# A change to a kernel

A Trainium2 kernel in raw Bass. Each change is traced through the code before it is run; then its result is given, and at the end why.

## The inputs

From the reference program:

~~~python
D_MODEL = 1024
BATCH = 1
SEQ = 1024
DEPTH = 1
CTX_LEN = 256
GRID_W = 64
N_MOD = 9
EPS = 1e-6
D_FF = 2816
ATTN_HEADS = 8
ATTN_KV_HEADS = 2
HEAD_DIM = 64
ROPE_AXIS_DIM = HEAD_DIM // 2
ROPE_THETA = 10000.0
BLOCK_Q = 128
GLA_HEADS = 4
GLA_DK = 64
GLA_DV = 128
GLA_RANK = 16
GLA_GATE_NORM = 16.0
GLA_CHUNK = 64
ATTN_Q_W = ATTN_HEADS * HEAD_DIM
ATTN_KV_W = ATTN_KV_HEADS * HEAD_DIM
GLA_K_W = GLA_HEADS * GLA_DK
GLA_V_W = GLA_HEADS * GLA_DV
N_BRANCH = 2
IN_SIZES = (ATTN_Q_W, ATTN_KV_W, ATTN_KV_W, GLA_K_W, GLA_K_W, GLA_V_W, GLA_V_W, 2 * GLA_RANK, N_BRANCH * D_MODEL)
IN_SPLITS = tuple(int(v) for v in np.cumsum(IN_SIZES)[:-1])
IN_WIDTH = int(sum(IN_SIZES))
kernel_name = "hybrid_gqa_gla_macaron_dit_layer"
_drawn_inputs = setup_inputs
def setup_inputs(seed: int = 0) -> dict:
    key = jax.random.key(seed)
    ks = jax.random.split(key, 19)
    def nrm(k, shape, scale):
        return jax.random.normal(k, shape, jnp.float32) * scale
    D = D_MODEL
    return {
        "x": nrm(ks[0], (BATCH, SEQ, D), 1.0),
        "c": nrm(ks[1], (BATCH, D), 1.0),
        "ctx": nrm(ks[2], (BATCH, CTX_LEN, D), 1.0),
        "c_ctx": nrm(ks[3], (D,), 1.0),
        "w_mod": nrm(ks[4], (DEPTH, D, N_MOD * D), 0.5 * D ** -0.5),
        "b_mod": nrm(ks[5], (DEPTH, N_MOD * D), 0.02),
        "g_norm": 1.0 + nrm(ks[6], (DEPTH, 3, D), 0.02),
        "w_ffn_up": nrm(ks[7], (DEPTH, 2, D, 2 * D_FF), D ** -0.5),
        "w_ffn_down": nrm(ks[8], (DEPTH, 2, D_FF, D), D_FF ** -0.5),
        "w_in": nrm(ks[9], (DEPTH, D, IN_WIDTH), D ** -0.5),
        "g_q": 1.0 + nrm(ks[10], (DEPTH, HEAD_DIM), 0.02),
        "g_k": 1.0 + nrm(ks[11], (DEPTH, HEAD_DIM), 0.02),
        "w_decay": nrm(ks[12], (DEPTH, 2, GLA_RANK, GLA_K_W), GLA_RANK ** -0.5),
        "b_decay": nrm(ks[13], (DEPTH, 2, GLA_K_W), 0.1),
        "g_gla": 1.0 + nrm(ks[14], (DEPTH, GLA_DV), 0.02),
        "w_branch": nrm(ks[15], (DEPTH, N_BRANCH, ATTN_Q_W, D), ATTN_Q_W ** -0.5),
        "b_gate": nrm(ks[16], (DEPTH, N_BRANCH * D), 0.1),
        "w_out": nrm(ks[17], (DEPTH, D, D), D ** -0.5),
        "g_final": 1.0 + nrm(ks[18], (D,), 0.02),
    }
def setup_inputs(seed=0):
    import zlib
    import numpy as np
    out = dict(_drawn_inputs(seed))
    spreads = {}
    factors = {'ctx': 5.422,
     'c_ctx': 4.585,
     'b_mod': 3.422,
     'g_norm': 8.0,
     'g_q': 8.0,
     'g_k': 8.0,
     'w_decay': 2.808,
     'b_decay': 8.0,
     'g_gla': 8.0,
     'b_gate': 8.0,
     'g_final': 2.904}
    for name, (base, spread) in spreads.items():
        noise = np.random.default_rng([zlib.crc32(name.encode()), seed]).standard_normal(out[name].shape)
        drawn = base * np.exp(spread * noise) if base else spread * noise
        out[name] = __import__('jax').numpy.asarray(drawn.astype(out[name].dtype))
    for name, factor in factors.items():
        out[name] = (out[name] * factor).astype(out[name].dtype)
    return out
~~~

## The kernel

This version passes the check below. Parts that the changes do not touch are left out, as marked.

~~~python
from contextlib import ExitStack
import concourse.bass as bass
from concourse import mybir
import numpy as np
F32 = mybir.dt.float32
F32R = mybir.dt.float32r
I32 = mybir.dt.int32
ALU = mybir.AluOpType
ACT = mybir.ActivationFunctionType
AX_X = mybir.AxisListType.X
P = 128
D = 1024
KT = D // P
SEQ = 1024
CTX = 256
TOK = SEQ + CTX
# ... lines 17 to 19 left out
GLA_HEADS, DK, DV = 4, 64, 128
# ... lines 21 to 26 left out
ALL = LAT + [(1024, 256)]
C_Q, C_K, C_V = 0, 512, 640
C_GQ, C_GK, C_GV, C_GZ, C_LOW, C_GATE = 768, 1024, 1280, 1792, 2304, 2336
A_BMOD, A_GNORM, A_GFINAL, A_BGATE, A_C = 0, 72, 96, 104, 120
# ... lines 31 to 33 left out
K_ID, K_ONES, K_BLK, K_PERM, K_MASK = 0, 1, 2, 3, 4
N_CONST = K_MASK + N_LEVELS
PANEL0 = 2
CHUNK = 128
N_CHUNKS = TOK // CHUNK
LAT_CHUNKS = SEQ // CHUNK
def shape_constants():
# ... lines 41 to 46 left out
    for n in range(N_LEVELS):
        half = CHUNK >> (n + 1)
        same = i[:, None] // (2 * half) == i[None, :] // (2 * half)
        other = (i[:, None] // half) != (i[None, :] // half)
        c[:, K_MASK + n] = same & other
    return c.reshape(P, N_CONST * P)
def rope_tables():
    axis = HD // 2
    freqs = np.float32(ROPE_THETA) ** (-np.arange(0, axis, 2, dtype=np.float32) / np.float32(axis))
    t = np.arange(SEQ)
# ... lines 57 to 62 left out
def build(nc, x, c, ctx_in, c_ctx, w_mod, b_mod, g_norm, w_ffn_up, w_ffn_down, w_in, g_q, g_k,
# ... lines 64 to 66 left out
    def at(name, kb, shape, dt=F32):
        return nc.alloc_sbuf_tensor_at(name, [P, *shape], dt, offset=base + int(kb * 1024))
    def sem(name):
        return stack.enter_context(nc.semaphore(name))
# ... lines 71 to 77 stand in the diff
    silu_a = at("silu_a", 164, [3, 512])
    prod = at("prod", 170, [2, 512])
    sq = at("sq", 174, [2, 512])
    rstd = at("rstd", 178, [TOK])
    cols_a, cols_b = at("cols_a", 183, [P]), at("cols_b", 183.5, [16])
    modv = at("modv", 184, [72, 2])
    coef = at("coef", 184.75, [3, KT, 2])
    gates = at("gates", 185, [3, KT, 2])
    silu_c = at("silu_c", 185.25, [KT, 2])
# ... lines 87 to 89 left out
    y_rows = at("y_rows", 104, [2, D])
    h1 = at("h1", 40, [KT, SEQ])
    n1h, n1l = at("n1h", 0, [KT, SEQ], F32R), at("n1l", 72, [KT, SEQ], F32R)
    hidh1, hidl1 = at("hidh1", 120, [2, SEQ], F32R), at("hidl1", 128, [2, SEQ], F32R)
    y_fin = at("y_fin", 0, [KT, SEQ])
    ident = cst[:, K_ID, :]
    ones = cst[:, K_ONES, :]
    psum = stack.enter_context(nc.psum_tensor("psum", [P, 8 * 512], F32))
    ps = [psum[:, 512 * i:512 * (i + 1)] for i in range(8)]
# ... lines 99 to 102 left out
    const_loaded = sem("const_loaded")
    rows_loaded = [sem(f"rows_loaded{i}") for i in range(TOK // P)]
    cols_ready = sem("cols_ready")
    cols_copied = sem("cols_copied")
# ... lines 107 to 119 stand in the diff
        dve.wait_ge(panel_used, 2 * q + par - 1)
        nc.vector.tensor_copy(wh[:, par, 0:n], raw[:, par, 0:n]).then_inc(panel_split, 1)
        dve.wait_ge(panel_split, 4 * q + 2 * par + 1)
        nc.vector.tensor_tensor(wl[:, par, 0:n], raw[:, par, 0:n], wh[:, par, 0:n].bitcast(F32),
                                ALU.subtract).then_inc(panel_split, 1)
    def pn(p):
        return (p // 2, p % 2)
# ... lines 127 to 130 left out
    def wait_panel(pe, p):
        q, par = p
        pe.wait_ge(panel_split, 4 * q + 2 * par + 2)
    def three(pe, o, hi_w, lo_w, hi_x, lo_x, first, last):
# ... lines 135 to 140 stand in the diff
            (vec_a[A_BMOD:A_BMOD + 72, :], rows(b_mod[0])),
            (vec_a[A_GNORM:A_GNORM + 24, :], g_norm[0].rearrange("i (r c) -> (i r) c", c=P)),
            (vec_a[A_GFINAL:A_GFINAL + 8, :], rows(g_final)),
            (vec_a[A_BGATE:A_BGATE + 16, :], rows(b_gate[0])),
# ... lines 145 to 151 left out
        sp.dma_start(cst[:, :, :], consts.rearrange("p (n c) -> p n c", c=P)).then_inc(const_loaded, 16)
        for dst, src in vec:
            sp.dma_start(dst, src).then_inc(vec_loaded, 16)
        for i in range(TOK // P):
# ... lines 156 to 165 stand in the diff
        pe.wait_ge(vec_loaded, 16 * N_VEC_DMA)
        pe.transpose(ps[7][:, 0:P], vec_a[:, :], ident).then_inc(cols_ready, 1)
        pe.transpose(ps[7][:, P:P + B_ROWS], vec_b[0:B_ROWS, :], ident[0:B_ROWS, 0:B_ROWS]).then_inc(cols_ready, 1)
        for i in range(TOK // P):
            pe.wait_ge(rows_loaded[i], 16)
            for q in range(2):
                u = 2 * i + q
                if u >= 6:
                    pe.wait_ge(turn_evac_s if q else turn_evac_v, (u - 6) // 2 + 1)
                for k in range(4):
                    mm = pe.transpose(ps[u % 6][:, k * P:(k + 1) * P],
                                      x_rows[:, i, (4 * q + k) * P:(4 * q + k + 1) * P], ident)
# ... lines 178 to 192 stand in the diff
            nc_copy(u, h0[:, 4 * q:4 * q + 4, i * P:(i + 1) * P],
                    ps[u % 6][:, :].rearrange("p (k t) -> p k t", k=4)).then_inc(done, 1)
    def load_act(act):
        act.wait_ge(cols_copied, 2)
        nc.scalar.activation(silu_c[:, :, 0], cols_a[:, A_C:A_C + 8], ACT.Silu).then_inc(silu_c_done, 1)
        nc.scalar.activation(silu_c[:, :, 1], cols_b[:, B_CCTX:B_CCTX + 8], ACT.Silu).then_inc(silu_c_done, 1)
# ... lines 199 to 201 left out
        turn_evac(copy, 1, turn_evac_s)
    def load_dve(dve):
        dve.wait_ge(cols_ready, 2)
        nc.vector.tensor_copy(cols_a[:, :], ps[7][:, 0:P]).then_inc(cols_copied, 1)
        nc.vector.tensor_copy(cols_b[:, 0:B_ROWS], ps[7][:, P:P + B_ROWS]).then_inc(cols_copied, 1)
        def copy(u, o, i):
            dve.wait_ge(turned, u + 1)
# ... lines 209 to 229 stand in the diff
        scaled, plain_done, hi_done, lo_done = sem("scaled"), sem("plain_done"), sem("hi_done"), sem("lo_done")
        def __init__(self, c0, i, h, hi, lo, chunks, final=None):
            self.i, self.h, self.hi, self.lo, self.chunks, self.final = i, h, hi, lo, chunks, final
            self.c0, self.u0 = c0, KT * c0
        def normed(self, eng, c):
            eng.wait_ge(self.lo_done, self.u0 + KT * (c + 1))
        def act(self, act, ready):
# ... lines 237 to 246 left out
            for c, (t0, w) in enumerate(self.chunks):
# ... lines 248 to 253 left out
                s = 1 if t0 >= SEQ else 0
                for k in range(KT):
                    u = c * KT + k
                    a, b = coef[:, self.i, k, s:s + 1], modv[:, 8 * 3 * self.i + k, s:s + 1]
                    act.wait_ge(self.scaled, self.u0 + u + 1)
                    if u >= 2:
                        act.wait_ge(self.lo_done, self.u0 + u - 1)
                    nc.scalar.activation(norm_f[:, u % 2, 0:w], norm_t[:, u % 2, 0:w], ACT.Identity,
# ... lines 262 to 275 stand in the diff
                t0, w = self.chunks[c]
                dve.wait_ge(self.hi_done, self.u0 + u + 1)
                nc.vector.tensor_tensor(self.lo[:, k, t0:t0 + w], norm_f[:, u % 2, 0:w],
                                        self.hi[:, k, t0:t0 + w].bitcast(F32), ALU.subtract)\
                    .then_inc(self.lo_done, 1)
            for c, (t0, w) in enumerate(self.chunks):
                dve.wait_ge(self.sq_used, self.u0 + KT * (c + 1))
                nc.vector.tensor_scalar(rstd[:, t0:t0 + w], ps[c][:, 0:w], 1.0 / D, EPS, ALU.mult, ALU.add)\
                    .then_inc(self.ms_done, 1)
                dve.wait_ge(self.root_done, self.c0 + c + 1)
                nc.vector.reciprocal(rstd[:, t0:t0 + w], rstd[:, t0:t0 + w]).then_inc(self.rstd_done, 1)
                dve.wait_ge(self.rstd_done, self.c0 + c + 1)
                for k in range(KT):
                    u = c * KT + k
                    if self.final is not None:
                        nc.vector.scalar_tensor_tensor(self.final[:, k, t0:t0 + w], self.h[:, k, t0:t0 + w],
                                                       cols_a[:, A_GFINAL + k:A_GFINAL + k + 1],
                                                       rstd[:, t0:t0 + w], ALU.mult, ALU.mult)\
                            .then_inc(self.scaled, 1)
                        continue
                    nc.vector.tensor_tensor(norm_t[:, u % 2, 0:w], self.h[:, k, t0:t0 + w], rstd[:, t0:t0 + w],
# ... lines 297 to 302 stand in the diff
        GROUPS = D_FF // 256
        def __init__(self, tag, f, gate_i, h, norm, hid_hi, hid_lo, chunks, panel0):
            self.f, self.gate_i, self.h, self.norm = f, gate_i, h, norm
            self.hh, self.hl, self.chunks, self.panel0 = hid_hi, hid_lo, chunks, panel0
# ... lines 307 to 312 left out
            self.end_panel = panel0 + 6 * self.GROUPS
# ... lines 314 to 317 left out
        def panel(self, g, j):
            return (3 * g + (self.panel0 + j) // 2, (self.panel0 + j) % 2)
        def slot(self, j):
            return (self.panel0 + j) % 2
# ... lines 322 to 333 left out
        def pe(self, pe):
            C = len(self.chunks)
            def body(g, last):
                for j in range(4):
                    t, half = j // 2, j % 2
                    wait_panel(pe, self.panel(g, j))
                    for c, (t0, w) in enumerate(self.chunks):
                        if j == 0:
                            self.norm.normed(pe, c)
                        pe.wait_ge(self.b_free if half else self.a_free, g * (2 * C) + (t * C + c + 1))
                        o = ps[c + 3 * half][:, 0:w]
                        for k in range(KT):
                            mm = three(pe, o, wh[:, self.slot(j), k * P:(k + 1) * P],
                                       wl[:, self.slot(j), k * P:(k + 1) * P],
                                       self.norm.hi[:, k, t0:t0 + w], self.norm.lo[:, k, t0:t0 + w],
                                       k == 0, k == KT - 1)
                        mm.then_inc(self.up_done if c < C - 1 else panel_used, 1)
                for j in range(4, 6):
                    wait_panel(pe, self.panel(g, j))
                    for n in range(4):
                        for c, (t0, w) in enumerate(self.chunks):
                            i = ((j - 4) * 4 + n) * C + c
                            if j == 4 and n == 0:
                                pe.wait_ge(self.hid_done, g * (4 * C) + 2 * (C + c) + 2)
                            pe.wait_ge(self.down_free, g * (8 * C) + (i + 1))
                            o = ps[6 + i % 2][:, 0:w]
                            for k in range(2):
                                cols = slice(k * 512 + n * P, k * 512 + (n + 1) * P)
                                mm = three(pe, o, wh[:, self.slot(j), cols], wl[:, self.slot(j), cols],
                                           self.hh[:, k, t0:t0 + w], self.hl[:, k, t0:t0 + w], k == 0, k == 1)
                            mm.then_inc(self.down_done if not (n == 3 and c == C - 1) else panel_used, 1)
            self.run(pe, body)
        def wait_up(self, eng, g, t, half, c):
            C = len(self.chunks)
            if c < C - 1:
                eng.wait_ge(self.up_done, g * (4 * (C - 1)) + ((2 * t + half) * (C - 1) + c + 1))
            else:
                eng.wait_ge(panel_used, g * 6 + (self.panel0 + 2 * t + half + 1))
# ... lines 372 to 378 left out
                        act.wait_ge(self.b_free, g * (2 * C) + (t * C + c + 1))
                        nc.scalar.activation(silu_a[:, c, 0:w], ps[c][:, 0:w], ACT.Silu).then_inc(self.a_free, 1)
            self.run(act, body)
        def dve(self, dve):
# ... lines 383 to 389 stand in the diff
                    self.wait_up(dve, g, t, 1, c)
                    dve.wait_ge(self.a_free, g * (2 * C) + (u + C + 1))
                    nc.vector.tensor_tensor(prod[:, c % 2, 0:w], silu_a[:, c, 0:w], ps[3 + c][:, 0:w],
                                            ALU.mult).then_inc(self.b_free, 1)
                    dve.wait_ge(self.b_free, g * (2 * C) + (u + C + 1))
                    nc.vector.tensor_copy(self.hh[:, t, t0:t0 + w], prod[:, c % 2, 0:w]).then_inc(self.hid_done, 1)
                    dve.wait_ge(self.hid_done, g * (4 * C) + (2 * u + 1))
                    nc.vector.tensor_tensor(self.hl[:, t, t0:t0 + w], prod[:, c % 2, 0:w],
                                            self.hh[:, t, t0:t0 + w].bitcast(F32), ALU.subtract)\
                        .then_inc(self.hid_done, 1)
            def residual(g, j):
                for n in range(4):
                    for c, (t0, w) in enumerate(self.chunks):
                        i = ((j - 4) * 4 + n) * C + c
                        if n == 3 and c == C - 1:
                            dve.wait_ge(panel_used, g * 6 + (self.panel0 + j + 1))
                        else:
                            dve.wait_ge(self.down_done, g * (8 * C - 2) + (i - (j - 4) + 1))
                        s = 1 if t0 >= SEQ else 0
                        k = (j - 4) * 4 + n
                        hk = self.h[:, k, t0:t0 + w]
                        nc.vector.scalar_tensor_tensor(hk, ps[6 + i % 2][:, 0:w], gates[:, self.gate_i, k, s:s + 1],
                                                       hk, ALU.mult, ALU.add).then_inc(self.down_free, 1)
            def body(g, last):
                for j in range(6):
                    if not (last and j == 5):
                        split_panel(dve, self.panel(g, j + 1))
                    if j in (1, 3):
                        hidden(g, j // 2)
                    if j >= 4:
                        if j == 4:
                            dve.wait_ge(self.down_free, g * (8 * C) + 2)
                        residual(g, j)
            self.run(dve, body)
        def wait_end(self, eng):
            eng.wait_ge(self.down_free, 2 + 8 * len(self.chunks) * self.GROUPS)
    def result_pe(pe, ready):
        for i in range(SEQ // P):
            ready(pe, i)
            for q in range(2):
# ... lines 430 to 432 left out
                for k in range(4):
                    mm = pe.transpose(ps[2 + u % 6][:, k * P:(k + 1) * P],
                                      y_fin[:, 4 * q + k, i * P:(i + 1) * P], ident)
                mm.then_inc(fin_turned, 1)
    def result_copy(eng, q, copy, done):
        for i in range(SEQ // P):
# ... lines 439 to 443 left out
    def result_sp(sp):
        for i in range(SEQ // P):
# ... lines 446 to 448 left out
        for b in range(2):
            sp.wait_ge(out_stored[b], 16 * (SEQ // P // 2))
    gk_f, gv_f = at("gk_f", 0, [2, TOK]), at("gv_f", 10, [4, TOK])
    k_f, v_f = at("k_f", 30, [TOK]), at("v_f", 35, [TOK])
    q_f = at("q_f", 120, [4, SEQ])
    gq_f, low_f = at("gq_f", 193, [2, SEQ]), at("low_f", 201, [TOK])
# ... lines 455 to 466 left out
    gla_o = at("gla_o", 10, [GLA_HEADS, SEQ])
# ... lines 468 to 471 left out
    gz_s = at("gz_s", 80, [GLA_HEADS, SEQ])
    gla_n = at("gla_n", 164, [2, 512])
    glah, glal = at("glah", 40, [GLA_HEADS, SEQ], F32R), at("glal", 56, [GLA_HEADS, SEQ], F32R)
    rope_t = at("rope_t", 164, [2, SEQ])
# ... lines 476 to 479 left out
    qs = at("qs", 72, [HEADS, SEQ], F32R)
# ... lines 481 to 489 left out
    ah, al = at("ah", 104, [4, SEQ], F32R), at("al", 120, [4, SEQ], F32R)
    merge_gate = at("merge_gate", 164, [2, 2, SEQ])
    ma, mb = at("ma", 193, [2, 512]), at("mb", 197, [2, 512])
    mh, ml = at("mh", 0, [KT, SEQ], F32R), at("ml", 72, [KT, SEQ], F32R)
    h_dram = nc.dram_tensor("h_saved", (P, KT, SEQ), F32, kind="Internal").ap()
    gate_dram = nc.dram_tensor("gates_saved", (20, P, SEQ), F32, kind="Internal").ap()
# ... lines 496 to 503 left out
    win += [(C_GATE + i * P, P, LAT, 4 + i) for i in range(16)]
    win_units = [(i, c) for i, (_, _, chunks, _) in enumerate(win) for c in range(len(chunks))]
    win_done, win_evac = sem("win_done"), sem("win_evac")
# ... lines 507 to 519 stand in the diff
            p = panel0 + i
            wait_panel(pe, pn(p))
            for c, (t0, w) in enumerate(chunks):
                if i == 0:
# ... lines 524 to 526 left out
                for k in range(KT):
                    cols = slice(k * m, (k + 1) * m)
                    mm = three(pe, ps[u % 8][0:m, 0:w], wh[:, p % 2, cols], wl[:, p % 2, cols],
                               norm.hi[:, k, t0:t0 + w], norm.lo[:, k, t0:t0 + w], k == 0, k == KT - 1)
                mm.then_inc(win_done if c < len(chunks) - 1 else panel_used, 1)
                u += 1
    def win_act(act, panel0):
        act.wait_ge(h_saved, 16)
        inner, kept = 0, sum(len(ch) for _, _, ch, _ in win[:N_KEPT])
        for u, (i, c) in enumerate(win_units):
# ... lines 537 to 541 left out
            else:
                act.wait_ge(panel_used, panel0 + i + 1)
# ... lines 544 to 552 left out
            else:
                b = A_BGATE + target - 4
                nc.scalar.activation(staged[:, n % 4, :], src, ACT.Sigmoid, bias=cols_a[:, b:b + 1])\
                    .then_inc(win_evac, 1)
            act.wait_ge(win_evac, u + 1)
# ... lines 558 to 564 stand in the diff
    g_logit, g_min, g_la = sem("g_logit"), sem("g_min"), sem("g_la")
    g_scan = sem("g_scan")
    g_last, g_elast, g_diff, g_dexp, g_kk = sem("g_last"), sem("g_elast"), sem("g_diff"), sem("g_dexp"), sem("g_kk")
    g_vt, g_vcopy = sem("g_vt"), sem("g_vcopy")
# ... lines 569 to 582 left out
    def gla_state_pe(pe, n_win_units):
        pe.wait_ge(win_evac, n_win_units)
        for ch in range(N_CHUNKS):
            if ch >= 2:
                pe.wait_ge(g_vcopy, ch - 1)
            for j in range(4):
                mm = pe.transpose(ps[4 + ch % 2][:, j * P:(j + 1) * P], gv_f[:, j, ch * P:(ch + 1) * P], ident)
            mm.then_inc(g_vt, 1)
# ... lines 591 to 597 left out
        for s, (d, ch, _, _) in enumerate(steps):
# ... lines 599 to 601 left out
            for t in range(2):
                mm = pe.transpose(ps[s % 2][:, t * P:(t + 1) * P], kk[:, 2 * d + t, ch * P:(ch + 1) * P], ident)
            mm.then_inc(g_kt, 1)
# ... lines 605 to 608 left out
            for hd in (0, 2, 1, 3):
                r = DK * (hd % 2)
                mm = pe.matmul(ps[2 + 2 * (s % 2) + hd % 2][r:r + DK, (hd // 2) * P:(hd // 2 + 1) * P],
                               ktok[:, s % 2, hd * DK:(hd + 1) * DK], vtok[:, ch, hd * DV:(hd + 1) * DV],
                               start=(hd < 2), stop=True, skip_group_check=True)
            mm.then_inc(g_ds, 1)
# ... lines 615 to 640 left out
    def gla_state_dve(dve):
        nc.vector.memset(wdec[0:2 * RANK, :], 0.0).then_inc(dec_zero, 1)
        for u, (j, c) in enumerate(dec_units):
# ... lines 644 to 646 left out
            nc.vector.tensor_scalar(lsb[:, u % 2, 0:w], ps[u % 2][:, 0:w], b, 0.0, ALU.add, ALU.min)\
# ... lines 648 to 653 left out
        for j in range(4):
            for ch in range(N_CHUNKS):
# ... lines 656 to 660 left out
                nc.vector.tensor_tensor_scan(o, ones, i, 0.0, ALU.mult, ALU.add).then_inc(g_scan, 1)
# ... lines 662 to 666 left out
        def decayed_keys(j):
            dve.wait_ge(g_dexp, j + 1)
            nc.vector.tensor_tensor(kk[:, j, :], dexp[:, j % 2, :], gk_f[:, j % 2, :], ALU.mult).then_inc(g_kk, 1)
        for j in range(4):
# ... lines 671 to 673 left out
            nc.vector.tensor_tensor(dexp[:, j % 2, :].rearrange("p (n t) -> p n t", t=P), v,
                                    last[:, j, :].unsqueeze(2).to_broadcast([P, N_CHUNKS, P]),
# ... lines 676 to 680 left out
        for s, (d, ch, src, dst) in enumerate(steps):
# ... lines 682 to 684 left out
            for t in range(2):
                for par in range(2):
# ... lines 687 to 691 left out
                    else:
                        nc.vector.scalar_tensor_tensor(states[r, d, dst, t, :], states[r, d, src, t, :],
                                                       elast[r, 2 * d + t, ch:ch + 1], ds, ALU.mult, ALU.add)\
# ... lines 695 to 702 left out
    def gla_intra_pe(pe):
        for hf in range(2):
            for lv in range(N_SCORES):
# ... lines 706 to 711 left out
                for cc in range(4):
                    for hd in range(GLA_HEADS):
# ... lines 714 to 718 left out
                        mm = pe.matmul(ps[bank_of(par, cc)][:, col:col + P], w, qc[r, t, tok],
                                       start=True, stop=True)
                mm.then_inc(g_sc, 1)
# ... lines 722 to 725 left out
            for cc in range(4):
                ch = 4 * hf + cc
                for hd in range(GLA_HEADS):
# ... lines 729 to 732 left out
                    for d in range(2):
                        mm = pe.matmul(o, states[r, d, ch, t, :], qdec[r, d, t, cc * P:(cc + 1) * P],
                                       start=False, stop=(d == 1))
            mm.then_inc(g_oz, 1)
# ... lines 737 to 750 left out
    def gla_intra_dve(dve):
        dve.wait_ge(g_state, len(steps))
        for hf in range(2):
# ... lines 754 to 756 left out
            nc.vector.tensor_scalar(qc[:, :, :], gq_f[:, :, tok], 2 * DK ** -0.5, None, ALU.mult).then_inc(g_qk, 2)
            for d in range(2):
                dve.wait_ge(g_qde, 2 * hf + d + 1)
                nc.vector.scalar_tensor_tensor(qdec[:, d, :, :], gq_f[:, :, tok], DK ** -0.5, qdec[:, d, :, :],
                                               ALU.mult, ALU.mult).then_inc(g_qd, 1)
            def differences(lv):
# ... lines 763 to 766 left out
                for t in range(2):
# ... lines 768 to 775 left out
                    fref = fl[:, :, s - 1:s].to_broadcast([P, n, s])
                    bref = br[:, :, 0:1].to_broadcast([P, n, s])
# ... lines 778 to 781 left out
            def products(lv):
# ... lines 783 to 785 left out
                nc.vector.scalar_tensor_tensor(qc[:, :, :], gq_f[:, :, tok], DK ** -0.5, eq[:, :, :],
                                               ALU.mult, ALU.mult).then_inc(g_qk, 1)
                nc.vector.tensor_tensor(kc[:, :, :], gk_f[:, :, tok], ek[:, :, :], ALU.mult).then_inc(g_qk, 1)
            def take(lv):
                g = hf * N_SCORES + lv
                dve.wait_ge(g_sc, g + 1)
                for b in range(4):
# ... lines 793 to 799 left out
                    else:
                        dve.wait_ge(g_pred, 4 * g + b - 3)
                        m = cst[:, K_MASK + lv - 1:K_MASK + lv, :].bitcast(I32).to_broadcast([P, 4, P])
# ... lines 803 to 818 left out
        sem(n) for n in ("z_loaded", "o_sq", "o_ss", "o_ms", "o_root", "o_inv", "o_norm", "o_gate", "o_hi", "o_lo"))
# ... lines 820 to 845 left out
    def gla_out_dve(dve):
        def stat(u):
# ... lines 848 to 850 left out
            nc.vector.tensor_scalar(eq[:, u % 2, :], ps[u % 2][:, :], 1.0 / DV, EPS, ALU.mult, ALU.add)\
# ... lines 852 to 854 left out
        for u, (hd, c) in enumerate(o_units):
# ... lines 856 to 863 left out
            nc.vector.scalar_tensor_tensor(gla_n[:, 0, :], gla_o[:, hd, t], cols_b[:, B_GGLA:B_GGLA + 1],
                                           ek[:, u % 2, :], ALU.mult, ALU.mult).then_inc(o_norm, 1)
            dve.wait_ge(o_norm, u + 1)
            nc.vector.tensor_tensor(gla_n[:, 1, :], gla_n[:, 0, :], gz_s[:, hd, t], ALU.mult).then_inc(o_gate, 1)
# ... lines 868 to 874 left out
        sem(n) for n in ("rope_loaded", "k_sq", "k_ss", "k_ms", "k_root", "k_inv", "k_norm", "k_perm", "k_a", "k_b",
                         "k_rot", "k_hi", "k_lo"))
# ... lines 877 to 898 left out
    def qk_pe(pe):
        pe.wait_ge(o_ms, 8)
        for n in range(3):
            for b in range(4 if n < 2 else 2):
                kt = 4 * n + b
                mm = pe.transpose(ps[4 + n][:, b * P:(b + 1) * P], v_f[:, kt * P:(kt + 1) * P], ident)
            mm.then_inc(v_turned, 1)
# ... lines 906 to 924 left out
    def qk_dve(dve):
# ... lines 926 to 934 left out
        def stat(u):
            w = ALL[qk_units[u][2]][1]
            dve.wait_ge(k_ss, u + 1)
            nc.vector.tensor_scalar(qk_r[:, u % 2, 0:w], ps[u % 2][:, 0:w], 1.0 / HD, EPS, ALU.mult, ALU.add)\
# ... lines 939 to 944 left out
        for u, unit in enumerate(qk_units):
# ... lines 946 to 953 left out
            nc.vector.scalar_tensor_tensor(qn[:, u % 2, 0:w], src, g, qk_r[:, u % 2, 0:w], ALU.mult, ALU.mult)\
                .then_inc(k_norm, 1)
            dve.wait_ge(k_norm, u + 1)
            if c < 2:
                perms += 1
                nc.vector.tensor_tensor(rot[:, u % 2, 0:w], qn[:, u % 2, 0:w], rope_t[:, 0, t0:t0 + w], ALU.mult)\
                    .then_inc(k_a, 1)
                dve.wait_ge(k_perm, perms)
                nc.vector.tensor_tensor(rot_b[:, u % 2, 0:w], ps[2 + u % 2][:, 0:w], rope_t[:, 1, t0:t0 + w],
                                        ALU.mult).then_inc(k_b, 1)
                dve.wait_ge(k_a, perms)
                dve.wait_ge(k_b, u + 1)
                nc.vector.tensor_tensor(rot[:, u % 2, 0:w], rot[:, u % 2, 0:w], rot_b[:, u % 2, 0:w], ALU.add)\
# ... lines 967 to 971 left out
            for half in range(2):
                own = slice(HD * half, HD * half + HD)
                other = slice(HD * (1 - half), HD * (1 - half) + HD)
                r = rot[own, u % 2, 0:w]
                if kind == "q":
                    hd = 2 * t + half
# ... lines 978 to 983 left out
                else:
                    nc.vector.tensor_copy(kh[own, half, t0:t0 + w], r).then_inc(k_hi, 1)
                    nc.vector.tensor_copy(kh[other, half, t0:t0 + w], r).then_inc(k_hi, 1)
                    hi_n += 2
                    dve.wait_ge(k_hi, hi_n)
                    for o in (own, other):
                        nc.vector.tensor_tensor(kl[o, half, t0:t0 + w], r, kh[own, half, t0:t0 + w].bitcast(F32),
# ... lines 991 to 994 left out
        sem(n) for n in ("s_lat", "s_ctx", "mx_done", "nm_done", "exp_lat", "exp_ctx", "rt_done", "ri_done", "dg_done"))
    t_done, p_hi, p_lo, pv_done = (sem(n) for n in ("t_done", "p_hi", "p_lo", "pv_done"))
    ot_done, os_done, a_hi, a_lo = (sem(n) for n in ("ot_done", "os_done", "a_hi", "a_lo"))
    Q_BLOCKS = SEQ // P
    N_STEP = HEADS * Q_BLOCKS
# ... lines 1000 to 1002 left out
    K_TILES = TOK // P
    def latent_scores(i):
        return psum[:, SEQ * (i % 2):SEQ * (i % 2 + 1)]
# ... lines 1006 to 1009 left out
    def att_pe(pe):
        pe.wait_ge(k_lo, N_K_LO)
        pe.wait_ge(v_lo, 3)
        def score(i, context):
# ... lines 1014 to 1019 left out
            for t0, w in ALL[2:] if context else LAT:
# ... lines 1021 to 1023 left out
                mm = pe.matmul(o, q, kl[:, kv, t0:t0 + w], start=False, stop=True)
            mm.then_inc(s_ctx if context else s_lat, 1)
        def turn(i, groups):
            pe.wait_ge(exp_lat, i + 1)
            pe.wait_ge(dg_done, i + 1)
            for r in groups:
                a, b = TGROUPS[r]
                n = TG * i + r
                if n >= 2:
                    pe.wait_ge(p_lo, n - 1)
                for kt in range(a, b):
                    mm = pe.matmul(turned_of(i, r)[:, (kt - a) * P:(kt - a + 1) * P],
                                   probs[i % 3][:, kt * P:(kt + 1) * P], diag[:, i % 2, :], start=True, stop=True)
                mm.then_inc(t_done, 1)
        def values(v, tiles):
# ... lines 1039 to 1043 left out
            for kt in tiles:
                w = vv[:, kt, kv, :, :].rearrange("p a d -> p (a d)")
                pe.matmul(o, w, pth[:, v % 2, kt, :], start=(kt == 0), stop=False)
                mm = pe.matmul(o, w, ptl[:, v % 2, kt, :], start=False, stop=(kt == K_TILES - 1))
            if K_TILES - 1 in tiles:
                mm.then_inc(pv_done, 1)
# ... lines 1050 to 1052 left out
        for i in range(N_STEP + 4):
            if 2 <= i < N_STEP + 2:
                turn(i - 2, (2,))
# ... lines 1056 to 1059 left out
            if 1 <= i <= N_STEP:
                turn(i - 1, (0, 1))
            if i + 2 < N_STEP:
                score(i + 2, False)
    def att_act(act):
        def exp_context(i):
# ... lines 1066 to 1068 left out
            nc.scalar.activation(probs[i % 3][:, SEQ:TOK], context_scores, ACT.Exp, bias=nmax[:, i:i + 1],
                                 scale=SCALE, accum_out=rs[:, i, 1:2]).then_inc(exp_ctx, 1)
        def exp_latent(i):
            nc.scalar.activation(probs[i % 3][:, 0:SEQ], latent_scores(i), ACT.Exp, bias=nmax[:, i:i + 1],
# ... lines 1073 to 1099 left out
    def att_dve(dve):
# ... lines 1101 to 1105 left out
        def bias(i):
            dve.wait_ge(mx_done, 2 * (i + 1))
            nc.vector.tensor_scalar(nmax[:, i:i + 1], mtot[:, i, 0:1], mtot[:, i, 1:2], -SCALE, ALU.max, ALU.mult)\
# ... lines 1109 to 1116 left out
        def total(i):
            dve.wait_ge(exp_ctx, i + 1)
            dve.wait_ge(exp_lat, i + 1)
            nc.vector.tensor_tensor(rtot[:, i:i + 1], rs[:, i, 0:1], rs[:, i, 1:2], ALU.add).then_inc(rt_done, 1)
# ... lines 1121 to 1123 left out
        def diagonal(i):
# ... lines 1125 to 1127 left out
            nc.vector.tensor_scalar(diag[:, i % 2, :], ident, rinv[:, i:i + 1], None, ALU.mult).then_inc(dg_done, 1)
        def finish(v, stage):
# ... lines 1130 to 1132 left out
            if stage == 0:
                dve.wait_ge(ot_done, v + 1)
                nc.vector.tensor_tensor(att_t[rows, 1, v % 2, :], ps[7][0:HD, 0:256],
                                        att_t[0:HD, 0, v % 2, :], ALU.add).then_inc(os_done, 1)
# ... lines 1137 to 1143 left out
        for i in range(N_STEP + 5):
            before = 1 <= i <= N_STEP
            if i < N_STEP:
                maxima(i)
            if before:
# ... lines 1149 to 1151 left out
            if before:
                inverse(i - 1)
            for r in range(TG):
                if 2 <= i < N_STEP + 2:
                    low(i - 2, r)
                if r == 0 and before:
# ... lines 1158 to 1164 left out
    def merge_sp(sp, panel0):
        wb = w_branch[0].rearrange("b (k p) n -> p (b k) n", p=P)
        sp.wait_ge(a_lo, N_PAIR)
        for n in range(KT):
            load_panel(sp, pn(panel0 + n), raw[:, (panel0 + n) % 2, :].rearrange("p (k n) -> p k n", k=KT),
# ... lines 1170 to 1176 left out
        for n in range(KT):
            load_panel(sp, pn(panel0 + KT + n), raw[:, (panel0 + KT + n) % 2, :].rearrange("p (k n) -> p k n", k=KT),
                       wo[:, :, n * P:(n + 1) * P])
            if n == 0:
                sp.wait_ge(panel_used, panel0 + KT)
                sp.wait_ge(h_saved, 16)
                sp.dma_start(h1[:, :, :], h_dram).then_inc(h_back, 16)
    def merge_pe(pe, panel0):
        pe.wait_ge(a_lo, N_PAIR)
        for n in range(KT):
            p = panel0 + n
            wait_panel(pe, pn(p))
            for b, (hi, lo) in enumerate(((ah, al), (glah, glal))):
                for c, (t0, w) in enumerate(LAT):
# ... lines 1191 to 1193 left out
                    for k in range(4):
                        cols = slice((4 * b + k) * P, (4 * b + k + 1) * P)
                        mm = three(pe, ps[u % 8][:, :], wh[:, p % 2, cols], wl[:, p % 2, cols],
                                   hi[:, k, t0:t0 + w], lo[:, k, t0:t0 + w], k == 0, k == 3)
                    mm.then_inc(m_done if (b, c) != (1, 1) else panel_used, 1)
        pe.wait_ge(m_lo, 16)
        for n in range(KT):
            p = panel0 + KT + n
            wait_panel(pe, pn(p))
            for c, (t0, w) in enumerate(LAT):
# ... lines 1204 to 1206 left out
                for k in range(KT):
                    cols = slice(k * P, (k + 1) * P)
                    mm = three(pe, ps[u % 8][:, :], wh[:, p % 2, cols], wl[:, p % 2, cols],
                               mh[:, k, t0:t0 + w], ml[:, k, t0:t0 + w], k == 0, k == KT - 1)
                mm.then_inc(w_done if c == 0 else panel_used, 1)
    def merge_dve(dve, panel0):
        split_panel(dve, pn(panel0))
        for n in range(KT):
            p = panel0 + n
            split_panel(dve, pn(p + 1))
            dve.wait_ge(gate_loaded[n % 2], 16 * (n // 2 + 1))
            for b in range(2):
                for c, (t0, w) in enumerate(LAT):
# ... lines 1220 to 1223 left out
                    nc.vector.tensor_tensor((mb if b else ma)[:, c, :], ps[(4 * n + 2 * b + c) % 8][:, :],
                                            merge_gate[:, n % 2, b, t0:t0 + w], ALU.mult)\
                        .then_inc(m_t2 if b else m_t1, 1)
            for c, (t0, w) in enumerate(LAT):
# ... lines 1228 to 1230 left out
                nc.vector.tensor_tensor(ma[:, c, :], ma[:, c, :], mb[:, c, :], ALU.add).then_inc(m_sum, 1)
# ... lines 1232 to 1236 left out
        for n in range(KT):
            p = panel0 + KT + n
            if n + 1 < KT:
                split_panel(dve, pn(p + 1))
            if n == 0:
                dve.wait_ge(h_back, 16)
            for c, (t0, w) in enumerate(LAT):
# ... lines 1244 to 1248 left out
                nc.vector.scalar_tensor_tensor(hk, ps[(2 * n + c) % 8][:, :], gates[:, 1, n, 0:1], hk,
                                               ALU.mult, ALU.add).then_inc(w_res, 1)
    norm0 = Norm(0, 0, h0, nh0, nl0, ALL)
    ffn0 = Ffn("f0", 0, 0, h0, norm0, hidh0, hidl0, ALL, PANEL0)
    norm1 = Norm(3, 1, h0, nh0, nl0, ALL)
    win_p0 = ffn0.end_panel
    merge_p0 = win_p0 + len(win)
    norm2 = Norm(6, 2, h1, n1h, n1l, LAT)
    ffn1_p0 = merge_p0 + 2 * KT
    ffn1 = Ffn("f1", 1, 2, h1, norm2, hidh1, hidl1, LAT, ffn1_p0)
# ... lines 1259 to 1263 left out
    def _(sp):
        load_sp(sp)
        ffn0.sp(sp)
        win_sp(sp, win_p0, ffn0, norm1)
# ... lines 1268 to 1272 left out
        result_sp(sp)
    @block.scalar
    def _(act):
        load_act(act)
# ... lines 1277 to 1283 stand in the diff
        win_act(act, win_p0)
        gla_state_act(act)
        gla_intra_act(act)
        gla_out_act(act)
# ... lines 1288 to 1290 left out
        ffn1.act(act)
        norm3.act(act, once(ffn1.wait_end))
        result_copy(act, 1, lambda o, i: nc.scalar.activation(o, i, ACT.Copy), fin_evac_s)
    @block.tensor
# ... lines 1295 to 1301 stand in the diff
        gla_state_pe(pe, len(win_units))
        gla_intra_pe(pe)
        gla_out_pe(pe)
        qk_pe(pe)
# ... lines 1306 to 1309 left out
        norm3.pe(pe)
        result_pe(pe, lambda pe, i: pe.wait_ge(norm3.scaled, norm3.u0 + KT * (1 + i // 4)) if i % 4 == 0 else None)
    @block.vector
    def _(dve):
# ... lines 1314 to 1322 stand in the diff
        gla_state_dve(dve)
        gla_intra_dve(dve)
        gla_out_dve(dve)
        qk_dve(dve)
# ... lines 1327 to 1332 stand in the diff
        norm3.dve(dve)
        result_copy(dve, 0, lambda o, i: nc.vector.tensor_copy(o, i), fin_evac_v)
    stack.close()
_INS = ["x", "c", "ctx", "c_ctx", "w_mod", "b_mod", "g_norm", "w_ffn_up", "w_ffn_down", "w_in", "g_q", "g_k",
        "w_decay", "b_decay", "g_gla", "w_branch", "b_gate", "w_out", "g_final"]
_OUTS = [((1, SEQ, D), "float32")]
# ... lines 1339 to 1358 left out
~~~

## The check

Each version is built for the chip and then run in the instruction-level simulator with its race detector on. The run must end, and the outputs must be finite and agree with the reference within bounds. A version can fail by a data race, a semaphore race, a deadlock, NaN or inf, wrong values, a read of memory that it has not written, or a refusal by the build. The simulator fills memory that was never written with NaN and refuses most reads of bytes that still belong to an earlier tile.

## Change 1, to the kernel above

~~~diff
--- before.py
+++ after.py
@@ -71,7 +71,8 @@
     h0 = at("h0", 0, [KT, TOK])
     nh0, nl0 = at("nh0", 40, [KT, TOK], F32R), at("nl0", 80, [KT, TOK], F32R)
     x_rows = at("x_rows", 40, [TOK // P, D])
-    mod_raw = at("mod_raw", 120, [4, KT, P])
+    mod_raw = [at("mod_raw0", 120, [4, 512]), at("mod_raw1", 128, [4, 512]), at("mod_raw2", 164, [4, 512])]
+    mod_row = at("mod_row", 201, [2, 512])
     hidh0, hidl0 = at("hidh0", 120, [2, TOK], F32R), at("hidl0", 130, [2, TOK], F32R)
     raw = at("raw", 140, [2, 1024])
     wh, wl = at("wh", 148, [2, 1024], F32R), at("wl", 156, [2, 1024], F32R)
@@ -107,13 +108,13 @@
     turned = sem("turned")
     turn_evac_v, turn_evac_s = sem("turn_evac_v"), sem("turn_evac_s")
     silu_c_done = sem("silu_c_done")
-    mod_loaded = [sem(f"mod_loaded{i}") for i in range(4)]
+    mod_loaded = [sem(f"mod_loaded{i}") for i in range(3)]
     mod_product = sem("mod_product")
+    mod_copied, mod_turned = sem("mod_copied"), sem("mod_turned")
     mod_evac = sem("mod_evac")
     coef_done = sem("coef_done")
     out_stored = [sem("out_stored0"), sem("out_stored1")]
     fin_turned, fin_evac_v, fin_evac_s = sem("fin_turned"), sem("fin_evac_v"), sem("fin_evac_s")
-    n_mod = 72
     def split_panel(dve, p, n=1024):
         q, par = p
         dve.wait_ge(raw_loaded[par], 16 * q)
@@ -135,6 +136,8 @@
         pe.matmul(o, hi_w, hi_x, start=first, stop=False)
         pe.matmul(o, hi_w, lo_x, start=False, stop=False)
         return pe.matmul(o, lo_w, hi_x, start=False, stop=last)
+    MOD_BLOCKS = 9 * D // 512
+    MOD_GROUP = MOD_BLOCKS // 3
     def load_sp(sp):
         rows = lambda a: a.rearrange("(r c) -> r c", c=P)
         vec = [
@@ -156,10 +159,12 @@
             src = x[0, i * P:(i + 1) * P, :] if i < SEQ // P else ctx_in[0, i * P - SEQ:(i + 1) * P - SEQ, :]
             sp.dma_start(x_rows[:, i, :], src).then_inc(rows_loaded[i], 16)
         mod_v = w_mod[0].rearrange("(k p) n -> p k n", p=P)
-        for p in range(n_mod):
-            if p >= 4:
-                sp.wait_ge(mod_product, p - 3)
-            sp.dma_start(mod_raw[:, p % 4, :, :], mod_v[:, :, p * P:(p + 1) * P]).then_inc(mod_loaded[p % 4], 16)
+        for p in range(2 * MOD_BLOCKS):
+            n, half = p // 2, p % 2
+            if p >= 3:
+                sp.wait_ge(mod_product, p - 2)
+            sp.dma_start(mod_raw[p % 3][:, :, :], mod_v[:, 4 * half:4 * half + 4, n * 512:(n + 1) * 512])\
+                .then_inc(mod_loaded[p % 3], 16)
     N_VEC_DMA = 12
     def load_pe(pe):
         pe.wait_ge(const_loaded, 16)
@@ -178,15 +183,49 @@
                 mm.then_inc(turned, 1)
         pe.wait_ge(silu_c_done, 2)
         pe.wait_ge(cols_copied, 2)
-        for p in range(n_mod):
-            b = p // 8
-            if p % 8 == 0 and b >= 2:
-                pe.wait_ge(mod_evac, b - 1)
-            pe.wait_ge(mod_loaded[p % 4], 16 * (p // 4 + 1))
-            for k in range(KT):
-                mm = pe.matmul(ps[6 + b % 2][:, 2 * (p % 8):2 * (p % 8) + 2], mod_raw[:, p % 4, k, :],
-                               silu_c[:, k, :], start=(k == 0), stop=(k == KT - 1))
-            mm.then_inc(mod_product, 1)
+        pe.wait_ge(turn_evac_v, 10)
+        pe.wait_ge(turn_evac_s, 10)
+    def mod_pe(pe, blocks, to_turn):
+        def turn(n):
+            pe.wait_ge(mod_copied, n + 1)
+            for q in range(4):
+                m = 4 * (n % MOD_GROUP) + q
+                mm = pe.transpose(ps[3 + n // MOD_GROUP][:, 2 * m:2 * m + 2],
+                                  mod_row[0:2, n % 2, q * P:(q + 1) * P], ident[0:2, 0:2])
+            mm.then_inc(mod_turned, 1)
+        for n in blocks:
+            if n >= 2:
+                pe.wait_ge(mod_copied, n - 1)
+            for half in range(2):
+                p = 2 * n + half
+                pe.wait_ge(mod_loaded[p % 3], 16 * (p // 3 + 1))
+                for k in range(4):
+                    mm = pe.matmul(ps[6 + n % 2][0:2, :], silu_c[:, 4 * half + k, :], mod_raw[p % 3][:, k, :],
+                                   start=(p % 2 == 0 and k == 0), stop=(p % 2 == 1 and k == 3))
+                mm.then_inc(mod_product, 1)
+            if n - 2 in to_turn:
+                turn(n - 2)
+        for n in blocks[-2:]:
+            if n in to_turn:
+                turn(n)
+    def mod_copy(dve, n):
+        dve.wait_ge(mod_product, 2 * (n + 1))
+        if n >= 2:
+            dve.wait_ge(mod_turned, n - 1)
+        nc.vector.tensor_copy(mod_row[0:2, n % 2, :], ps[6 + n % 2][0:2, :]).then_inc(mod_copied, 1)
+    def mod_finish(dve, i):
+        dve.wait_ge(mod_turned, MOD_GROUP * (i + 1))
+        nc.vector.tensor_tensor(modv[:, 24 * i:24 * i + 24, :],
+                                ps[3 + i][:, 0:48].rearrange("p (n s) -> p n s", s=2),
+                                cols_a[:, A_BMOD + 24 * i:A_BMOD + 24 * i + 24].unsqueeze(2)
+                                .to_broadcast([P, 24, 2]), ALU.add).then_inc(mod_evac, 1)
+        dve.wait_ge(mod_evac, i + 1)
+        nc.vector.scalar_tensor_tensor(
+            coef[:, i, :, :], modv[:, 8 * (3 * i + 1):8 * (3 * i + 2), :], 1.0,
+            cols_a[:, A_GNORM + 8 * i:A_GNORM + 8 * i + 8].unsqueeze(2).to_broadcast([P, 8, 2]),
+            ALU.add, ALU.mult).then_inc(coef_done, 1)
+        nc.vector.tensor_scalar(gates[:, i, :, :], modv[:, 8 * (3 * i + 2):8 * (3 * i + 3), :],
+                                1.0 if i == 1 else 0.5, None, ALU.mult).then_inc(coef_done, 1)
     def turn_evac(nc_copy, q, done):
         for i in range(TOK // P):
             u = 2 * i + q
@@ -209,21 +248,6 @@
             return nc.vector.tensor_copy(o, i)
         turn_evac(copy, 0, turn_evac_v)
         dve.wait_ge(cols_copied, 2)
-        for b in range(n_mod // 8):
-            dve.wait_ge(mod_product, 8 * (b + 1))
-            nc.vector.tensor_tensor(modv[:, 8 * b:8 * b + 8, :],
-                                    ps[6 + b % 2][:, 0:16].rearrange("p (n s) -> p n s", s=2),
-                                    cols_a[:, A_BMOD + 8 * b:A_BMOD + 8 * b + 8].unsqueeze(2)
-                                    .to_broadcast([P, 8, 2]), ALU.add).then_inc(mod_evac, 1)
-            if b % 3 == 2:
-                i = b // 3
-                dve.wait_ge(mod_evac, b + 1)
-                nc.vector.scalar_tensor_tensor(
-                    coef[:, i, :, :], modv[:, 8 * (3 * i + 1):8 * (3 * i + 2), :], 1.0,
-                    cols_a[:, A_GNORM + 8 * i:A_GNORM + 8 * i + 8].unsqueeze(2).to_broadcast([P, 8, 2]),
-                    ALU.add, ALU.mult).then_inc(coef_done, 1)
-                nc.vector.tensor_scalar(gates[:, i, :, :], modv[:, 8 * (3 * i + 2):8 * (3 * i + 3), :],
-                                        1.0 if i == 1 else 0.5, None, ALU.mult).then_inc(coef_done, 1)
     class Norm:
         sq_done, sq_used = sem("sq_done"), sem("sq_used")
         ms_done, root_done, rstd_done = sem("ms_done"), sem("root_done"), sem("rstd_done")
@@ -262,14 +286,15 @@
                                          bias=b, scale=a).then_inc(self.plain_done, 1)
                     nc.scalar.activation(self.hi[:, k, t0:t0 + w], norm_t[:, u % 2, 0:w], ACT.Identity,
                                          bias=b, scale=a).then_inc(self.hi_done, 1)
-        def pe(self, pe):
+        def pe(self, pe, before=lambda c: None):
             for c, (t0, w) in enumerate(self.chunks):
+                before(c)
                 for k in range(KT):
                     u = c * KT + k
                     pe.wait_ge(self.sq_done, self.u0 + u + 1)
                     pe.matmul(ps[c][:, 0:w], ones, sq[:, u % 2, 0:w], start=(k == 0), stop=(k == KT - 1))\
                         .then_inc(self.sq_used, 1)
-        def dve(self, dve):
+        def dve(self, dve, after=lambda u: None):
             n = len(self.chunks)
             def lo(u):
                 c, k = divmod(u, KT)
@@ -297,6 +322,7 @@
                                             ALU.mult).then_inc(self.scaled, 1)
                     if u >= 1:
                         lo(u - 1)
+                    after(u)
             if self.final is None:
                 lo(n * KT - 1)
     class Ffn:
@@ -383,7 +409,6 @@
             C = len(self.chunks)
             dve.sem_inc(self.b_free, C)
             dve.sem_inc(self.down_free, 2)
-            split_panel(dve, pn(self.panel0))
             def hidden(g, t):
                 for c, (t0, w) in enumerate(self.chunks):
                     u = t * C + c
@@ -507,13 +532,14 @@
     saved = [sem(f"saved{i}") for i in range(4)]
     h_saved = sem("h_saved")
     def win_sp(sp, panel0, ffn0, norm):
-        ffn0.wait_end(sp)
-        sp.dma_start(h_dram, h0[:, :, 0:SEQ]).then_inc(h_saved, 16)
         w = w_in[0].rearrange("(k p) n -> p k n", p=P)
         for i, (col, width, _, _) in enumerate(win):
             p = panel0 + i
             load_panel(sp, pn(p), raw[:, p % 2, 0:KT * width].rearrange("p (k n) -> p k n", k=KT),
                        w[:, :, col:col + width])
+            if i == 0:
+                ffn0.wait_end(sp)
+                sp.dma_start(h_dram, h0[:, :, 0:SEQ]).then_inc(h_saved, 16)
     def win_pe(pe, panel0, norm):
         u = 0
         for i, (_, m, chunks, _) in enumerate(win):
@@ -558,7 +584,8 @@
             act.dma_start(gate_dram[target, :, t0:t0 + w], staged[:, n % 4, :]).then_inc(saved[n % 4], 16)
     def win_dve(dve, panel0):
         for i, (_, width, _, _) in enumerate(win):
-            split_panel(dve, pn(panel0 + i), KT * width)
+            if i >= 1:
+                split_panel(dve, pn(panel0 + i), KT * width)
     dec_loaded = sem("dec_loaded")
     dec_zero = sem("dec_zero")
     g_abs, g_exp, g_ln = sem("g_abs"), sem("g_exp"), sem("g_ln")
@@ -1277,7 +1304,7 @@
         def ready0(act):
             act.wait_ge(turn_evac_v, 10)
             act.wait_ge(turn_evac_s, 10)
-            act.wait_ge(coef_done, 6)
+            act.wait_ge(coef_done, 2)
         norm0.act(act, once(ready0))
         ffn0.act(act)
         norm1.act(act, once(ffn0.wait_end))
@@ -1295,7 +1322,10 @@
     def _(pe):
         pe.sem_inc(panel_used, PANEL0)
         load_pe(pe)
-        norm0.pe(pe)
+        mod_pe(pe, range(0, MOD_GROUP), range(0, MOD_GROUP))
+        first = range(MOD_GROUP, MOD_GROUP + 4)
+        norm0.pe(pe, lambda c: mod_pe(pe, first, first[:-2]) if c == 2 else None)
+        mod_pe(pe, range(MOD_GROUP + 4, MOD_BLOCKS), range(MOD_GROUP + 2, MOD_BLOCKS))
         ffn0.pe(pe)
         norm1.pe(pe)
         win_pe(pe, win_p0, norm1)
@@ -1314,9 +1344,19 @@
         dve.sem_inc(panel_split, 2 * PANEL0)
         load_dve(dve)
         dve.wait_ge(turn_evac_s, 10)
-        norm0.dve(dve)
+        for n in range(MOD_GROUP):
+            mod_copy(dve, n)
+        mod_finish(dve, 0)
+        due = {3: 6, 5: 7, 8: 8, 9: 9, 11: 10, 14: 11, 17: 12, 20: 13}
+        norm0.dve(dve, lambda u: mod_copy(dve, due[u]) if u in due else None)
+        split_panel(dve, pn(PANEL0))
+        for n in range(MOD_GROUP + len(due), MOD_BLOCKS):
+            mod_copy(dve, n)
+        mod_finish(dve, 1)
+        mod_finish(dve, 2)
         ffn0.dve(dve)
         ffn0.wait_end(dve)
+        split_panel(dve, pn(win_p0))
         norm1.dve(dve)
         win_dve(dve, win_p0)
         dve.wait_ge(win_evac, len(win_units))
@@ -1327,6 +1367,7 @@
         att_dve(dve)
         merge_dve(dve, merge_p0)
         dve.wait_ge(w_res, 16)
+        split_panel(dve, pn(ffn1_p0))
         norm2.dve(dve)
         ffn1.dve(dve)
         ffn1.wait_end(dve)
~~~

### Trace

1. Hunks in order.
   - SBUF: `mod_raw` becomes three 8 KiB buffers at 120, 128 and 164; `mod_row` (4 KiB) appears at 201.
   - Semaphores: three `mod_loaded`, new `mod_copied` and `mod_turned`; `n_mod` goes.
   - Constants: `MOD_BLOCKS` = 9216/512 = 18, `MOD_GROUP` = 6.
   - `load_sp`: 36 half-block DMAs, slot `p % 3`, gated by `mod_product`.
   - PE: `mod_pe`, products in banks 6 and 7, transposes into banks 3 to 5. `load_pe` gains waits on both `turn_evac` semaphores.
   - DVE: `mod_copy`, `mod_finish`; the old loop in `load_dve` goes.
   - `Norm.pe` and `Norm.dve` gain callbacks.
   - `Ffn.dve` loses its first `split_panel`; `win_dve` skips i = 0; `win_sp` loads panel 0 before the h0 save.
   - `ready0` waits for `coef_done` 2 instead of 6.
   - The PE and DVE blocks interleave the new calls; three `split_panel` calls are hoisted.

2. SBUF overlap. `mod_raw0` is 120 to 128 and `mod_raw1` 128 to 136, under `hidh0`/`hidl0`. `mod_raw2` is 164 to 172, under `silu_a` (164 to 170) and the front of `prod` (170 to 174). `sq` starts at 174, so `norm0` does not touch these buffers. The ffn0 writers wait on PE results (`up_done`, `panel_used`) issued after every `mod_pe` matmul, and the Trainium skill states that matmuls complete in program order. `mod_row` ends at 205; `low_f` at 201 is much later. The homes of the norm temporaries are left out, so a clash there is undecided.

3. Operands. The product has a stationary `silu_c` [128,2] and moving [128,512], giving [2,512] in one bank: eight matmuls with `start` at p even, k = 0 and `stop` at p odd, k = 3. The transpose of `mod_row[0:2, ..128]` with a [2,2] identity gives [128,2], at columns 2m with m from 0 to 23, which fills the 48 columns that `mod_finish` reads. Row 4k+q of each group is the 128-column panel that `modv` indexes. These shapes and this indexing agree.

4. PSUM sharing. Banks 0 to 5 carried the x transposes; `pe.wait_ge(turn_evac_v, 10)` and its twin cover their evacuation. Bank 7 is covered by `cols_copied` 2. Norm0 uses banks 0, 1, 2, disjoint from 3 to 5. Do the early credits in `Ffn.dve` (`sem_inc(self.b_free, C)`) release banks 4 and 5 too soon, given that sequencer instructions do not wait for the engine? `mod_finish` has `dve.wait_ge(mod_evac, i + 1)` after its only PSUM read, so the reads have completed first. That closes.

5. First group, n = 0 to 5. PE at n = 2 waits for `mod_copied` 1; DVE copies 0 on `mod_product` 2. PE turns n-2 after its product; DVE copy 2 waits for `mod_turned` 1. SP at p = 3 waits for `mod_product` 1. Each of these moves. `blocks[-2:]` turns 4 and 5, and `mod_finish(0)` sees `mod_turned` 6. `coef_done` reaches 2, and ACT may start norm0.

6. Middle group. PE runs n = 6 to 9 before the statistics of chunk 2; DVE copies 6 at u = 3, 7 at u = 5, 8 at u = 8, 9 at u = 9. Whether ACT's squares for chunk 1 are issued before DVE can block at u = 3 depends on lines left out of `Norm.act`; taken as passing here. After norm0's statistics PE runs n = 10 to 17, with DVE copies 10 to 13 at u = 11, 14, 17 and 20. `first[:-2]` turns 6 and 7. The next call starts at block 10 and turns 8 after it, so `mod_turned` keeps the order in which the copies need it.

7. End of norm0 on DVE. The order is `norm0.dve(...)`, then `split_panel(dve, pn(PANEL0))`, then `mod_copy` for n = 14 to 17, since `MOD_GROUP + len(due)` = 6 + 8. At the split, `mod_copied` stands at 14. `pn(2)` = (1, 0), so the split begins with `dve.wait_ge(raw_loaded[par], 16 * q)`, that is `raw_loaded[0]` >= 16. Who raises it, and can that engine get there with `mod_copied` at 14?

8. The SP block reads `load_sp(sp)`, then `ffn0.sp(sp)`. The panel load is issued after `load_sp` has issued all 36 modulation DMAs. The last waits are: p = 34 needs `mod_product` 32; p = 35 needs `mod_product` 33.

9. PE side. Each block raises `mod_product` twice, so blocks 0 to 15 give 32. Block 15 needs `mod_copied` 14, which holds after the copy at u = 20; its turn of 13 also needs 14. Block 16 begins with `pe.wait_ge(mod_copied, n - 1)` = 15. Copy 14 would raise it to 15, but that copy stands behind the split on DVE. So `mod_product` stops at 32.

10. SP side again. p = 34 passes at 32. p = 35 stops at `sp.wait_ge(mod_product, 33)`, and `ffn0.sp` is never reached. The cycle is: DVE waits for `raw_loaded[0]` from SP; SP waits for `mod_product` 33 from PE; PE waits for `mod_copied` 15 from DVE.

11. Could `raw_loaded` already hold 16? The first panel is q = 1, and one DMA's 16 equals `16 * q`, so the numbering leaves room for no advance credit. The panel credits printed are `panel_used` by `PANEL0` and `panel_split` by `2 * PANEL0`. A credit of 16 on `raw_loaded[0]` would let the first split read `raw` before its load. The `load_sp` tail, printed in full, contains no panel load; the omitted lines inside it lie in the vector list. The body of `Ffn.sp` is left out, but it follows `load_sp` on the same queue in any case. The cycle stands.

12. Could ACT break it? ACT is past `ready0` and waits on PE and DVE; no printed ACT line raises any of the three semaphores. The old code had no such cycle, because its DVE modulation loop finished before any panel split.

13. Other hoists. `split_panel(dve, pn(win_p0))` follows `ffn0.wait_end(dve)`, and `win_sp` now loads panel 0 before its own `wait_end`, so that load does not depend on the split. The ffn1 hoist follows the merge, and its load lies in SP lines left out. `coef[:, 1]` is covered for norm1 only through later DVE increments, such as those on `down_free`; VectorE's queue is strict FIFO per the Trainium skill, and the point lies beyond the stall.

14. Weighing. The three-engine cycle depends on counts alone, not on timing, and is met before ffn0. No race, value or build fault was found ahead of it; a stall inside norm0, from the hidden ACT order, would also be a hang. The forecast is a deadlock at `split_panel(dve, pn(PANEL0))`, with DVE, SP and PE waiting on each other.

Verdict before the run: it deadlocks (chance of passing: 4 in 100).

### Result

The version deadlocked.

~~~text
DeadlockException: Deadlock detected!
simulate(): machine quiescent with 5 timeline(s) still parked — deadlock:
  Core 0: PE waits for DVE, DVE waits for SP, SP waits for PE.
  The program has branches, so an instruction said to be still to come may never run.
  Core 0: PE is stuck at I-2974 (EventSemaphore, just before kernel.py:203): mod_copied (Sem126) is 14 and must be >= 15. DVE I-11099 (TensorCopy, kernel.py:215) would add 1, but comes 4 instructions after I-11093, where DVE is stuck; 3 more instructions would add to it.
  Core 0: DVE is stuck at I-11093 (EventSemaphore, just before kernel.py:122): raw_loaded0 (Sem100) is 0 and must be >= 16. SP I-256 (DMACopy, kernel.py:131) would add 16, but comes 5 instructions after I-237, where SP is stuck; 37 more instructions would add to it.
  Core 0: SP is stuck at I-237 (DMACopy, kernel.py:166): mod_product (Sem125) is 32 and must be >= 33. PE I-2978 (Matmult, kernel.py:203) would add 1, but comes 4 instructions after I-2974, where PE is stuck; 3 more instructions would add to it.
  Core 0: PL is stuck at I-14873 (EventSemaphore): barrier_Pool_Activation_PE_DVE_SP_gather (Sem96) is 0 and must be >= 4. SP I-14870 (Drain, just after kernel.py:473) would add 1, but comes 139 instructions after I-237, where SP is stuck; 3 more instructions would add to it.
  Core 0: ACT is stuck at I-14895 (FusedRegOps, just before kernel.py:406): up_done_f0 (Sem235) is 0 and must be >= 1. PE I-3058 (Matmult, kernel.py:138) would add 1, but comes 62 instructions after I-2974, where PE is stuck; 15 more instructions would add to it.
~~~

## Trying a fix

Steps 7 to 10 found this fault: DVE at the hoisted `split_panel(dve, pn(PANEL0))` with `raw_loaded0` 0 of 16, SP with `mod_product` 32 of 33, PE with `mod_copied` 14 of 15. The split must follow the loop over blocks 14 to 17.

~~~diff
--- before.py
+++ after.py
@@ -1350,7 +1350,7 @@
         due = {3: 6, 5: 7, 8: 8, 9: 9, 11: 10, 14: 11, 17: 12, 20: 13}
         norm0.dve(dve, lambda u: mod_copy(dve, due[u]) if u in due else None)
-        split_panel(dve, pn(PANEL0))
         for n in range(MOD_GROUP + len(due), MOD_BLOCKS):
             mod_copy(dve, n)
+        split_panel(dve, pn(PANEL0))
         mod_finish(dve, 1)
         mod_finish(dve, 2)
~~~

Copies 14 to 17 need only PE products and turns, so `mod_product` passes 33, SP issues its last modulation load and reaches `ffn0.sp`, and the split finds its panel. PE's blocks need no split. The other two hoists follow loads that do not wait for them in the printed lines. The risk is behind the stall: `coef_done` 4 and 6 are awaited nowhere printed and rest on VectorE order, and `ffn1`'s load is left out. A pass is likelier. Chance of passing: 86 in 100.

The patched version passed the check.

The pass confirms that the cycle is gone and that the check finds no second fault behind it; the patched version was not run on a chip. The patch cures the fault and keeps the rest of the change. "The split must follow the loop over blocks 14 to 17" is too strong: by the printed counts it could already stand after the copy for n = 14, which lets block 16 raise `mod_product` to 33. That placement was not run, and the body of `Ffn.sp`, which loads the panel, is left out. The placement gives up starting the split before copies 15 to 17. No hoist was tested alone.

## Why change 1 failed

The rule comes from the code's waits and program order: the wait on a panel load must come after the DVE copy on which, through PE, the last modulation load depends. Before the change the split stood in `Ffn.dve`, after the whole modulation loop of `load_dve`. A chip would hang too: the counts depend on no timing, and the Trainium skill's hang page names unsatisfiable semaphore waits as a cause.

The trace in hindsight. Steps 7 to 10 decided it, and they hold.

Step 6 took the left-out order of ACT's squares as passing; the failing run got through norm0, with DVE parked at the later split and ACT at `up_done_f0`, so that doubt closes for this build. Step 11's question whether `raw_loaded[0]` held an advance credit closes as well, since the message shows 0. Step 2 left the homes of the norm temporaries undecided, and step 13 left the ffn1 load unseen; the failing run settles neither, and the pass of the patched version shows only that the simulator objected to neither.

To carry over. When a consumer's wait on a load is hoisted above the last trips of a pipelined loop, count whether the loading queue can issue that load while those trips are still unmade, because its earlier loads may wait on credits that those trips release.
